# A change to a kernel

A Trainium2 kernel in Tile. Each change is traced through the code before it is run; then its result is given, and at the end why.

## The inputs

From the reference program:

~~~python
D_MODEL = 1024
BATCH = 1
SEQ = 128
DEPTH = 1
DEC_BATCH = 1
DEC_SEQ = 512
PAST_LEN = 128
GRID_W = 64
N_HEADS = 8
N_KV_HEADS = 2
HEAD_DIM = 128
KV_REP = N_HEADS // N_KV_HEADS
ATTN_W = N_HEADS * HEAD_DIM
KV_W = N_KV_HEADS * HEAD_DIM
ROPE_THETA = 10000.0
Q_BLOCK = 128
CONV_W = D_MODEL
CONV_K = 3
D_INNER = 2 * D_MODEL
SSD_HEADDIM = 64
N_SSD_HEADS = D_INNER // SSD_HEADDIM
N_SSD_GROUPS = 8
SSD_HPG = N_SSD_HEADS // N_SSD_GROUPS
D_STATE = 128
SSD_CONV_DIM = D_INNER + 2 * N_SSD_GROUPS * D_STATE
CHUNK = 128
D_FF = -(-8 * D_MODEL // 768) * 256
N_BRANCH = 3
IN_SIZES = (ATTN_W, KV_W, KV_W, CONV_W, CONV_W, CONV_W, D_INNER, SSD_CONV_DIM, 2 * N_SSD_HEADS, N_BRANCH * D_MODEL)
IN_DIM = sum(IN_SIZES)
EPS = 1e-6
kernel_name = 'hybrid_gated_attn_conv_ssd_diffusion_step'
_drawn_inputs = setup_inputs
def setup_inputs(seed: int = 0) -> dict:
    key = jax.random.key(seed)
    ks = iter(jax.random.split(key, 40))
    f32 = jnp.float32
    def nrm(shape, scale):
        return jax.random.normal(next(ks), shape, f32) * scale
    dt0 = jnp.exp(jax.random.uniform(next(ks), (DEPTH, 2, N_SSD_HEADS), f32, np.log(1e-3), np.log(1e-1)))
    return {
        'x_prompt': nrm((BATCH, SEQ, D_MODEL), 1.0),
        'x_sample': nrm((DEC_BATCH, DEC_SEQ, D_MODEL), 1.0),
        'c': nrm((DEC_BATCH, D_MODEL), 1.0),
        'cache_k': nrm((DEC_BATCH, DEPTH, PAST_LEN, N_KV_HEADS, HEAD_DIM), 1.0),
        'cache_v': nrm((DEC_BATCH, DEPTH, PAST_LEN, N_KV_HEADS, HEAD_DIM), 1.0),
        'state_ssd': nrm((DEC_BATCH, DEPTH, 2, N_SSD_HEADS, SSD_HEADDIM, D_STATE), 0.1),
        'c_ctx': nrm((D_MODEL,), 1.0),
        'ada_w': nrm((DEPTH, D_MODEL, 6 * D_MODEL), 0.5 * D_MODEL ** -0.5),
        'ada_b': nrm((DEPTH, 6 * D_MODEL), 0.02),
        'norm1_g': 1.0 + nrm((DEPTH, D_MODEL), 0.02),
        'norm2_g': 1.0 + nrm((DEPTH, D_MODEL), 0.02),
        'w_in': nrm((DEPTH, D_MODEL, IN_DIM), D_MODEL ** -0.5),
        'q_norm_g': 1.0 + nrm((DEPTH, HEAD_DIM), 0.02),
        'k_norm_g': 1.0 + nrm((DEPTH, HEAD_DIM), 0.02),
        'w_attn_o': nrm((DEPTH, ATTN_W, D_MODEL), ATTN_W ** -0.5),
        'conv_w': nrm((DEPTH, CONV_K, CONV_W), CONV_K ** -0.5),
        'w_conv_o': nrm((DEPTH, CONV_W, D_MODEL), CONV_W ** -0.5),
        'ssd_conv_w': nrm((DEPTH, CONV_K, SSD_CONV_DIM), CONV_K ** -0.5),
        'ssd_conv_b': nrm((DEPTH, SSD_CONV_DIM), 0.02),
        'ssd_dt_bias': dt0 + jnp.log(-jnp.expm1(-dt0)),
        'ssd_a_log': jnp.log(jax.random.uniform(next(ks), (DEPTH, 2, N_SSD_HEADS), f32, 1.0, 16.0)),
        'ssd_d': 1.0 + nrm((DEPTH, N_SSD_HEADS), 0.1),
        'ssd_norm_g': 1.0 + nrm((DEPTH, D_INNER), 0.02),
        'w_ssd_o': nrm((DEPTH, D_INNER, D_MODEL), D_INNER ** -0.5),
        'w_merge': nrm((DEPTH, D_MODEL, D_MODEL), D_MODEL ** -0.5),
        'ffn_w1': nrm((DEPTH, D_MODEL, 2 * D_FF), D_MODEL ** -0.5),
        'ffn_w2': nrm((DEPTH, D_FF, D_MODEL), D_FF ** -0.5),
    }
def setup_inputs(seed=0):
    import zlib
    import numpy as np
    out = dict(_drawn_inputs(seed))
    spreads = {}
    factors = {'cache_k': 8.0,
     'cache_v': 8.0,
     'state_ssd': 3.678,
     'norm2_g': 8.0,
     'q_norm_g': 8.0,
     'k_norm_g': 8.123,
     'ssd_d': 8.0,
     'ssd_norm_g': 21.422}
    for name, (base, spread) in spreads.items():
        noise = np.random.default_rng([zlib.crc32(name.encode()), seed]).standard_normal(out[name].shape)
        drawn = base * np.exp(spread * noise) if base else spread * noise
        out[name] = __import__('jax').numpy.asarray(drawn.astype(out[name].dtype))
    for name, factor in factors.items():
        out[name] = (out[name] * factor).astype(out[name].dtype)
    return out
~~~

## The kernel

This version passes the check below. Parts that the changes do not touch are left out, as marked.

~~~python
from contextlib import ExitStack, contextmanager
import numpy as np
import concourse.bass as bass
import concourse.tile as tile
from concourse import mybir
from concourse._compat import with_exitstack
F32 = mybir.dt.float32
F32R = mybir.dt.float32r
AF = mybir.ActivationFunctionType
ALU = mybir.AluOpType
AX = mybir.AxisListType
P = 128
D = 1024
KB = D // P
NLAT = 512
NCTX = 128
T = NLAT + NCTX
NT = T // P
HT = T // 2
# ... lines 20 to 24 left out
HP = 64
NS = 128
GW = HPG * HP
DFF = 2816
EPS = 1e-6
SCALE = HD ** -0.5
# ... lines 31 to 37 stand in the diff
C_SIN = C_COS + 4 * P
C_END = C_SIN + 4 * P
def f32(t):
    return t.bitcast(F32)
class Op:
    def __init__(self, hi, lo):
        self.hi, self.lo = hi, lo
    def __getitem__(self, i):
        return Op(self.hi[i], self.lo[i])
class Weights:
    def __init__(self, tiles):
# ... lines 49 to 54 stand in the diff
        self.tile = pool.tile
@with_exitstack
def layer_kernel(
    ctx: ExitStack,
    tc: tile.TileContext,
    consts, xF, cF, crows, cols, ada1, ada2, rows, w_dt, w_k, w_v, w_q, w_cv, w_x, w_bc, w_z,
    w_gt, w_ao, w_co, w_so, w_mg, w_f1, w_f2, cacheKT, cacheV, state,
    outF, new_k, new_v, new_s,
):
    nc = tc.nc
    pe, act, dve, pool = nc.tensor, nc.scalar, nc.vector, nc.gpsimd
    mult, add, sub = ALU.mult, ALU.add, ALU.subtract
    uid = [0]
    def nm(s):
        uid[0] += 1
        return f"{s}_{uid[0]}"
    const = ctx.enter_context(tc.tile_pool(name="const", bufs=1))
    hpool = ctx.enter_context(tc.tile_pool(name="hpool", bufs=2 * KB))
    wp = ctx.enter_context(tc.tile_pool(name="wp", bufs=2))
    fs = ctx.enter_context(tc.tile_pool(name="fs", bufs=8))
    dr = ctx.enter_context(tc.tile_pool(name="dr", bufs=1, space=bass.MemoryType.DRAM))
    def slot(p=None, tag="s", dt=F32, bufs=None):
        kw = {} if bufs is None else {"bufs": bufs}
        return (p or fs).tile([P, T], dt, tag=tag, name=nm(tag), **kw)
# ... lines 79 to 86 left out
    pv_ = {}
    for k, n in (("ab", 48), ("n1", 8), ("n2", 8), ("xcw", 96), ("xcb", 32), ("cw", 24), ("sg", 16)):
        pv_[k] = par[:, o:o + n]
        o += n
    rws = const.tile([P, rows.shape[0]], F32, name="rws")
    gq, gk = rws[:, 0:128], rws[:, 128:256]
# ... lines 93 to 97 left out
    A1 = const.tile([P, KB, 2], F32, name="A1")
    A2 = const.tile([P, KB, 2], F32, name="A2")
    ssq = const.tile([P, NT, NG], F32, name="ssq")
    D_o = dr.tile([NHEAD, P, T], F32, name="D_o")
    D_c = dr.tile([KB, P, T], F32, name="D_c")
# ... lines 103 to 108 stand in the diff
    def mx():
        return psums[-1].tile([P, 512], F32, tag="mx", name=nm("mx"), bufs=8 - 2 * psums[-1].n_acc)
    @contextmanager
    def psum(n_acc):
        with tc.tile_pool(name=nm("psum"), bufs=2, space=bass.MemoryType.PSUM) as p:
            psums.append(PsumPool(p, n_acc))
            yield
            psums.pop()
    def split(hi_t, lo_t, src, scale=None):
        if scale is None:
            act.copy(hi_t, src)
            dve.tensor_tensor(lo_t, src, f32(hi_t), op=sub)
        else:
            act.mul(hi_t, src, scale)
            dve.scalar_tensor_tensor(lo_t, src, scale, f32(hi_t), op0=mult, op1=sub)
        return Op(hi_t, lo_t)
    def wtiles(shape):
        out = []
        for tag in ("wh", "wl"):
# ... lines 128 to 130 left out
            out.append(t[:, :n].rearrange(f"p ({names}) -> p {names}", **dict(zip("abc", shape))))
        return Op(*out)
    def wraw(src, a, b, n=256):
        t = wp.tile([P, 4, 256], F32, tag="wr", name=nm("wr"), bufs=3)
        nc.sync.dma_start(t[:, :b - a, :n], src[:, a:b])
        return t[:, :b - a, :n]
    def wload(src, k=KB, n=256, urgent=True):
        out = []
        for a in range(0, k, 4):
            b = min(a + 4, k)
            raw, w = wraw(src, a, b, n), wtiles((b - a, n))
            with ExitStack() as pr:
                if urgent:
                    pr.enter_context(tc.high_priority())
                split(w.hi, w.lo, raw)
            out.append(w)
        return Weights(out)
    def qraw(src, a):
        t = wp.tile([P, 2, 4, P], F32, tag="wr", name=nm("wr"), bufs=3)
        nc.sync.dma_start(t, src[:, a])
        return t
    def qload(src):
        out = []
        for a in range(2):
            raw, w = qraw(src, a), wtiles((2, 4, P))
# ... lines 156 to 162 stand in the diff
        w = [wtiles((2, 4, P)) for _ in range(4)]
        with tc.high_priority():
            pool.tensor_tensor(s31[:, 1], r0[:, 1], r1[:, 1], op=add)
            pool.tensor_tensor(s31[:, 0], r0[:, 0], r0[:, 1], op=add)
            pool.tensor_tensor(s24[:, 0], s31[:, 1], r0[:, 0], op=add)
            pool.tensor_tensor(s24[:, 1], s24[:, 0], r1[:, 0], op=add)
            split(w[0].hi[:, 0], w[0].lo[:, 0], r0[:, 0])
            split(w[0].hi[:, 1], w[0].lo[:, 1], s24[:, 0])
            split(w[1].hi, w[1].lo, s31)
            split(w[2].hi, w[2].lo, r1)
            split(w[3].hi[:, 0], w[3].lo[:, 0], s24[:, 1])
        return w
    def sunit(src, forms, uv):
        w = sload(src)
        a, b, c, d = (mx()[:, :HT] for _ in range(4))
        u, v = uv[:, 0], uv[:, 1]
        def product(out, q, form, more=False):
            for i in range(KB // 2):
                l, x = w[q // 2][:, q % 2, i], forms[form][i]
                for j, (y, z) in enumerate(((l.hi, x.hi), (l.hi, x.lo), (l.lo, x.hi))):
                    pe.matmul(out, y, z, start=not more and i == 0 and j == 0, stop=i == KB // 2 - 1 and j == 2,
                              skip_group_check=True)
        def first(f, *args, **kw):
            with tc.high_priority():
                f(*args, **kw)
        def quarters(g):
            product(a, 0, "B11")
            first(act.copy, u, a)
            product(b, 1, "T2")
            first(dve.tensor_tensor, u, u, b, op=sub)
            product(c, 2, "T3")
            first(dve.tensor_tensor, v, c, u, op=sub)
            product(d, 3, "T1")
            first(dve.tensor_tensor, g[:, 3], v, d, op=sub)
            product(a, 4, "B21", True)
            product(c, 5, "T4", True)
            first(dve.tensor_tensor, g[:, 2], c, u, op=sub)
            product(d, 6, "B22", True)
# ... lines 201 to 206 stand in the diff
        pe.matmul(out, l.lo, r.hi, start=False, stop=stop)
    def bank(ps, e):
        return ps[e][:, :HT] if isinstance(ps, tuple) else ps[:, e, :HT]
    def fblock(ps, w, m, b, k, halves=(0, 1), first=True, last=True, start=0):
        for i in range(start, k):
            l = w[:, i, m * P:(m + 1) * P]
            for j, (x, y) in enumerate(((l.hi, b[i].hi), (l.hi, b[i].lo), (l.lo, b[i].hi))):
                for e in halves:
                    pe.matmul(bank(ps, e), x, y[:, e * HT:(e + 1) * HT], start=first and i == 0 and j == 0,
                              stop=last and i == k - 1 and j == 2)
    def fparts(ps, w, m):
        fblock(ps, w, m, h, KB // 2, last=False)
        yield
        fblock(ps, w, m, h, KB, first=False, start=KB // 2)
    def flat(ps):
        return ps.rearrange("p a b -> p (a b)")[:, :T]
    def hv(ps):
        return ps[:, :, :HT]
    def v2(t):
        return t.rearrange("p (a b) -> p a b", a=2)
    def tblock(out, b, blk, w, n=256):
        for i in range(KB):
            mm3(out, b[i][:, blk * P:(blk + 1) * P], w[:, i, :n], i == 0, i == KB - 1)
    def rms_scale(dst, src, n, tmp_pool):
        t = tmp_pool.tile(list(src.shape), F32, tag="rms", name=nm("rms"))
        dve.tensor_scalar(t, src, 1.0 / n, EPS, op0=mult, op1=add)
        pool.tensor_tensor(dst, t, half[:src.shape[0], :src.shape[1]], op=ALU.pow)
    def rowcast(rs, parts, tmp):
        pr = acc()
        lo, hi = parts[0][0], parts[-1][0] + parts[-1][1]
# ... lines 237 to 253 left out
    with tc.tile_pool(name="start", bufs=10) as sp, psum(2):
# ... lines 255 to 267 left out
        act.activation(th, cf, AF.Tanh, scale=0.5)
# ... lines 269 to 281 left out
        def modulation_split(k):
# ... lines 283 to 285 left out
            for i in range(0, KB, 4):
                split(ah[:, i:i + 4], al[:, i:i + 4], aw[:, i:i + 4])
            aws[k] = Op(ah, al)
        def modulation(k):
            pm, w = mx(), aws.pop(k)
            n = 4 if k in ADA_SPLIT else 2
            for i in range(KB):
                if k in ADA_SPLIT:
                    pe.matmul(pm[:n, :256], cr4[:, i, :], w.hi[:, i, :], start=i == 0, stop=False)
                    pe.matmul(pm[:n, :256], cr4[:, i, :], w.lo[:, i, :], start=False, stop=i == KB - 1)
# ... lines 296 to 298 left out
            act.copy(rows1[k][:n, :], pm[:n, :256])
        def modulated(k):
            pt = mx()
# ... lines 302 to 304 left out
            dve.tensor_tensor(mod1[:, k], pt[:, :4].rearrange("p (e s) -> p e s", s=2),
                              pv_["ab"][:, k:16:8].unsqueeze(2).to_broadcast([P, 2, 2]), op=add)
            dve.tensor_scalar(A1[:, k], mod1[:, k, 1], 1.0, pv_["n1"][:, k:k + 1], op0=add, op1=mult)
            hk = slot(sp, "sq", bufs=3)
            for s, (a, n) in enumerate(SEGS):
# ... lines 310 to 315 stand in the diff
            if k + 1 < KB and k + 1 not in aws:
                modulation_load(k + 1)
            if k + 1 in ADA_SPLIT:
                modulation_split(k + 1)
            if k == 1:
# ... lines 321 to 329 left out
    nlc = const.tile([P, NT, W64], F32, name="nlc")
    eas = const.tile([P, NT, W64], F32, name="eas")
    dte = const.tile([P, NT, W64], F32, name="dte")
    cd = const.tile([P, NT, W64], F32, name="cd")
    cw2 = const.tile([P, 128], F32, name="cw2")
    dve.tensor_scalar(cw2[:, :96], pv_["xcw"], 0.5, None, op0=mult)
    dve.tensor_scalar(cw2[:, 96:], pv_["xcb"], 0.5, None, op0=mult)
    def decays():
        N = NT * W64
        c3 = lambda x: x.rearrange("p (c n) -> p c n", n=W64)
        w = wload(w_dt, n=W64)
        ps = acc()
        for i in range(KB):
            l = w[:, i, :W64]
            for j, (x, y) in enumerate(((l.hi, h[i].hi), (l.hi, h[i].lo), (l.lo, h[i].hi))):
# ... lines 345 to 375 left out
        yield
        pa = mx()
        dirs = lambda x, d: x.rearrange("p (c g d r) -> p c g d r", d=2, g=NG, c=NT)[:, :, :, d, :]
        for d, tri in ((0, tri_f), (1, tri_b)):
            for c in range(NT):
                pe.matmul(dirs(pa[:, :N], d)[:, c], tri, dirs(v, d)[:, c], start=True, stop=True)
        dve.tensor_copy(acs, pa[:, :N])
        pt = mx()
        pe.matmul(pt[:, :N], ones, v, start=True, stop=True)
        dve.tensor_copy(tot, pt[:, :N])
        yield
# ... lines 387 to 389 left out
        dve.tensor_tensor(tot, tot, acs, op=sub)
# ... lines 391 to 394 left out
        dve.tensor_tensor(flat2(nlc), q, acs, op=sub)
        at = acc()
        for t in range(NT):
            pe.transpose(flat(at)[:W64, t * P:(t + 1) * P], acs[:, t * W64:(t + 1) * W64], ident)
        asb = slot()
# ... lines 400 to 438 stand in the diff
            dve.scalar_tensor_tensor(t[:, a + 1:a + n], x[:, a:a + n - 1], w0, t[:, a + 1:a + n], op0=mult, op1=add)
            dve.scalar_tensor_tensor(t[:, a:a + n - 1], x[:, a + 1:a + n], w2, t[:, a:a + n - 1], op0=mult, op1=add)
# ... lines 441 to 452 stand in the diff
        nc.sync.dma_start(cs, consts[:, C_COS:])
        cos = lambda t: cs[:, t * P:(t + 1) * P]
        sin = lambda t: cs[:, (4 + t) * P:(5 + t) * P]
        NKT = T + P
        kT = [Op(ap.tile([P, NKT], F32R, name=nm("kh"), bufs=1), ap.tile([P, NKT], F32R, name=nm("kl"), bufs=1))
              for _ in range(NKV)]
        vv = Op(ap.tile([P, 6, 256], F32R, name="vh", bufs=1), ap.tile([P, 6, 256], F32R, name="vl", bufs=1))
        def heads_norm_rope(w, g, store=None, out=None, eager=False):
            raw = ap.tile([P, NT, 256], F32, tag="raw", name=nm("raw"))
            out.append(raw)
            s = ap.tile([P, 2 * NT], F32, tag="ss", name=nm("ss"))
            r = ap.tile([P, 2 * NT], F32, tag="rr", name=nm("rr"))
            def norm(ts):
                c = slice(2 * ts[0], 2 * ts[-1] + 2)
                rms_scale(r[:, c], s[:, c], HD, ap)
                for t in ts:
                    for j in range(2):
                        x = raw[:, t, j * P:(j + 1) * P]
                        dve.scalar_tensor_tensor(x, x, r[:, 2 * t + j:2 * t + j + 1], g, op0=mult, op1=mult)
                if store is not None and ts[-1] == NT - 1:
                    nc.sync.dma_start(store, raw[:, NT - 1, :])
                for t in ts:
                    if t < 4:
                        rope(t)
            def rope(t):
                x = raw[:, t, :].rearrange("p (h d) -> p h d", h=2)
                y = ap.tile([P, 2, P], F32, tag="tmp", name=nm("rot"), bufs=3)
                xv = x.rearrange("p h (i two) -> p h i two", two=2)
                yv = y.rearrange("p h (i two) -> p h i two", two=2)
                sv = sin(t).rearrange("p (i two) -> p i two", two=2)
                for e in range(2):
                    dve.tensor_tensor(yv[:, :, :, e], xv[:, :, :, 1 - e],
                                      sv[:, :, e].unsqueeze(1).to_broadcast([P, 2, 64]), op=mult)
                dve.tensor_tensor(x, x, cos(t).unsqueeze(1).to_broadcast([P, 2, P]), op=mult)
                dve.tensor_tensor(x, x, y, op=add)
            for t in range(NT):
                pq = mx()
                tblock(pq[:, :256], h, t, w)
                sq = ap.tile([P, 256], F32, tag="tmp", name=nm("sq"), bufs=3)
                act.copy(raw[:, t, :], pq[:, :256])
                for j in range(2):
                    act.activation(sq[:, j * P:(j + 1) * P], raw[:, t, j * P:(j + 1) * P], AF.Square,
                                   accum_out=s[:, 2 * t + j:2 * t + j + 1])
                if eager:
                    norm([t])
                yield
            if not eager:
                norm(range(NT))
        def heads_T(raw, j, pieces):
            pt = acc()
            for t in range(NT):
                pe.transpose(flat(pt)[:, t * P:(t + 1) * P], raw[:, t, j * P:(j + 1) * P], ident)
            for dst, a, n in pieces:
                split(dst.hi, dst.lo, flat(pt)[:, a:a + n])
        kraw = []
        run(heads_norm_rope(wload(w_k), gk, new_k, kraw, True))
        wv = wload(w_v, urgent=False)
        for t in range(NT):
            pq = mx()
            tblock(pq[:, :256], h, t, wv)
            split(vv.hi[:, t, :], vv.lo[:, t, :], pq[:, :256])
            if t == NT - 1:
                vo = ap.tile([P, 256], F32, tag="tmp", name="vo", bufs=3)
                dve.tensor_copy(vo, pq[:, :256])
                nc.sync.dma_start(new_v, vo)
        cv = ap.tile([P, 256], F32, tag="tmp", name="cv", bufs=3)
        nc.sync.dma_start(cv, cacheV)
        split(vv.hi[:, 5, :], vv.lo[:, 5, :], cv)
        def scores(head, qT, qb):
# ... lines 522 to 528 stand in the diff
                for l, r, first, last in ((q.hi, kT[g].hi, True, False), (q.hi, kT[g].lo, False, False),
                                          (q.lo, kT[g].hi, False, True)):
                    for e in range(2):
                        pe.matmul(ps[:, e, :HT], l, r[:, P + e * HT:P + (e + 1) * HT], start=first, stop=last)
                sc, po, ax = hv(ps), v2(pr), AX.XY
            else:
                nk = P
                mm3(ps[:, 0, :P], q, kT[g][:, :P], True, True)
                sc, po, ax = ps[:, 0, :P], pr[:, :P], AX.X
            dve.tensor_reduce(m[:, 0:1], sc, op=ALU.max, axis=ax, negate=True)
            dve.tensor_scalar(m[:, 1:2], m[:, 0:1], SCALE, None, op0=mult)
            act.activation(po, sc, AF.Exp, bias=m[:, 1:2], scale=SCALE, accum_out=m[:, 2:3])
            dve.reciprocal(m[:, 3:4], m[:, 2:3])
            act.mul(pr[:, :nk], pr[:, :nk], m[:, 3:4])
            return pr[:, :nk]
        def probs_T(pr):
            pt = acc()
            for i in range(pr.shape[1] // P):
                pe.transpose(flat(pt)[:, i * P:(i + 1) * P], pr[:, i * P:(i + 1) * P], ident)
            return flat(pt)[:, :pr.shape[1]]
        class Head:
            def __init__(self, head, qT):
                self.head, self.qT, self.g = head, qT, head // (NHEAD // NKV)
            def score(self, qb):
                self.pr = getattr(self, "pr", {})
                self.pr[qb] = scores(self.head, self.qT, qb)
            def turn(self, qb):
                pt = probs_T(self.pr.pop(qb))
                if qb == 4:
                    self.cT = Op(ap.tile([P, P], F32R, tag="cTh", name=nm("cTh"), bufs=1),
                                 ap.tile([P, P], F32R, tag="cTl", name=nm("cTl"), bufs=1))
# ... lines 560 to 569 stand in the diff
                if qb == 1:
# ... lines 571 to 578 stand in the diff
                else:
                    pc = mx()
                    mm3(pc[:, :P], v[:, 4, :], self.cT, True, True)
                    act.copy(self.ob[:, NLAT:], pc[:, :P])
                    nc.sync.dma_start(D_o[self.head], self.ob)
        def q_T(raw, j):
            qT = Op(slot(ap, "qh", F32R, 3), slot(ap, "ql", F32R, 3))
            heads_T(raw, j, ((qT, 0, T),))
            return qT
        def keys_T(j):
            heads_T(kraw[0], j, ((kT[j][:, P:P + NLAT], 0, NLAT), (kT[j][:, :P], NLAT, P)))
            ck = ap.tile([P, P], F32, tag="ck", name=nm("ck"), bufs=1)
            nc.sync.dma_start(ck, cacheKT[j])
            split(kT[j].hi[:, T:], kT[j].lo[:, T:], ck)
        raws = {0: []}
        for n, _ in enumerate(heads_norm_rope(wload(w_q[0]), gq, None, raws[0], True)):
# ... lines 595 to 626 stand in the diff
                    assert i // 2 in done
                    heads.append(Head(i, q_T(raws[i // 2][0], i % 2)))
# ... lines 629 to 641 stand in the diff
            for wsrc, names in ((w_x[g], ("x0", "x1")), (w_bc[g], ("B", "C"))):
                w = wload(wsrc)
                for m, name in enumerate(names):
                    blk = 2 * g + m if name[0] == "x" else (16 + g if name == "B" else 24 + g)
                    ps = acc()
                    fblock(ps, w, m, h, KB)
                    xr, t, th = slot(), slot(gp, name), slot()
                    act.copy(v2(xr), hv(ps))
                    act.activation(v2(t), hv(ps), AF.Identity, bias=cw2[:, 96 + blk:97 + blk],
                                   scale=cw2[:, 3 * blk + 1:3 * blk + 2])
                    shifts(t, xr, cw2[:, 3 * blk:3 * blk + 1], cw2[:, 3 * blk + 2:3 * blk + 3])
                    act.activation(th, t, AF.Tanh)
                    dve.scalar_tensor_tensor(t, th, 1.0, t, op0=add, op1=mult)
                    out[name] = t
                    yield
            w = wload(w_z[g])
            zs = out["z"] = gp.tile([P, NT, GW], F32, tag="zs", name=nm("zs"))
            for t in range(NT):
                pz = mx()
                tblock(pz[:, :GW], h, t, w)
                th = gp.tile([P, GW], F32, tag="zt", name=nm("zt"))
                act.activation(th, pz[:, :GW], AF.Tanh, scale=0.5)
                dve.scalar_tensor_tensor(zs[:, t, :], th, 1.0, pz[:, :GW], op0=add, op1=mult)
                if t % 2:
                    yield
            yield
        def heads(t):
# ... lines 669 to 804 left out
    ph = ctx.enter_context(tc.tile_pool(name="ph", bufs=27))
# ... lines 806 to 810 left out
    def split_slots(raw, pl, scale=None, tag="s"):
        return split(slot(pl, tag, F32R), slot(pl, tag, F32R), raw, scale)
    def load_op(src, pl, tag="s"):
# ... lines 814 to 840 left out
        for _ in range(n):
# ... lines 842 to 849 left out
    def load_set(i):
        src, k0 = sets[i][:2]
# ... lines 852 to 856 left out
        if (br, k) not in gates:
# ... lines 858 to 862 left out
    for n, (i, mt) in enumerate(order):
        _, _, wo, br = sets[i]
# ... lines 865 to 895 left out
    run(mods)
    g1, sh2, sc2, g2 = (mod2[:, 8 * i:8 * i + 8, :] for i in range(4))
    modulation_pool.close()
    ff = ctx.enter_context(tc.tile_pool(name="ff", bufs=2))
    def quads():
        return ff.tile([P, 4, HT], F32, tag="g4", name=nm("g4"), bufs=4)
    x1 = []
    for k in range(KB):
        xr = slot(ph)
        nc.sync.dma_start(xr, xF[:, k, :])
        x1.append(xr)
    BLKS = ([(0, P, 0), (P, P, 1), (2 * P, HT - 2 * P, 2)], [(HT, P, 0), (HT + P, P, 1), (HT + 2 * P, HT - 2 * P, 2)])
    def gated_add(dst, ps, gcol, k, halves):
        for e, a, n, s in PIECES:
            if e in halves:
                dve.scalar_tensor_tensor(dst[:, a:a + n], bank(ps, e)[:, a - e * HT:a - e * HT + n], gcol[:, k, s:s + 1],
                                         dst[:, a:a + n], op0=mult, op1=add)
    def merge_half(e):
        sl = slice(e * HT, (e + 1) * HT)
        sq = slot(ph)
        for mt in range(4):
            w = wload(w_mg[mt])
            for m in range(2):
                k = 2 * mt + m
                ps = acc()
                fblock(ps, w, m, mops, KB, halves=(e,))
                gated_add(x1[k], ps, g1, k, (e,))
                q = slot() if k else sq
                act.activation(q[:, sl], x1[k][:, sl], AF.Square)
# ... lines 925 to 933 stand in the diff
        rr = rstd_row(sq, BLKS[e], pt2, fs)
        names = ("B11", "B21") if e == 0 else ("B12", "B22")
        for n in names:
            hf[n], forms[n] = quads(), [None] * 4
        for i in range(KB // 2):
            for n, k in zip(names, (i, i + 4)):
                t, y = slot(), hf[n][:, i]
                for f, a, c, s in PIECES:
                    if f == e:
                        x = t[:, a:a + c]
                        dve.scalar_tensor_tensor(x, x1[k][:, a:a + c], A2[:, k, s:s + 1], rr[:, a:a + c], op0=mult, op1=mult)
# ... lines 945 to 966 stand in the diff
    def hidden(i, raws):
        aops[i] = [split_slots(t, fs) for t in raws]
    sq0 = list(merge_half(0))[-1]
    second = merge_half(1)
    for n in range(2):
        next(second)
    norm_half(0, sq0)
    sq1 = list(second)[-1]
    wg, wu = qload(w_f1[0, 0]), qload(w_f1[1, 0])
    pss = [acc() for _ in range(4)]
    for n, (w, m) in enumerate(((wg, 0), (wg, 1), (wu, 0), (wu, 1))):
# ... lines 978 to 984 stand in the diff
    for ps in pss[:2]:
        th = slot(ph)
        act.activation(v2(th), hv(ps), AF.Tanh, scale=0.5)
        dve.scalar_tensor_tensor(v2(th), v2(th), 1.0, hv(ps), op0=add, op1=mult)
        ths.append(th)
    for th, ps in zip(ths, pss[2:]):
        dve.scalar_tensor_tensor(v2(th), v2(th), 0.5, hv(ps), op0=mult, op1=mult)
    hidden(0, ths)
    banks.close()
    ctx.enter_context(psum(0))
    def ff_gate(i):
        g, th = quads(), quads()
        uv = v2(slot(ph))
        a = sunit(w_f1[0, i], forms, uv)(g)
        act.activation(th[:, 0], a, AF.Tanh, scale=0.5)
        act.activation(th[:, 1:], g[:, 1:], AF.Tanh, scale=0.5)
# ... lines 1001 to 1003 left out
    def ff_up(i, th):
        g = quads()
        uv = v2(slot(ph))
        a = sunit(w_f1[1, i], forms, uv)(g)
# ... lines 1008 to 1010 left out
        hidden(i, (t[:, :T], t[:, T:]))
# ... lines 1012 to 1014 left out
        for mt in range(4):
# ... lines 1016 to 1054 left out
def _wt(w, n=256):
    k, m = w.shape
    return np.ascontiguousarray(w.reshape(k // P, P, m // n, n).transpose(2, 1, 0, 3))
def _quarters(w):
    t = _wt(w)
    return t.reshape(*t.shape[:2], 2, 4, 2, P).transpose(0, 1, 2, 4, 3, 5)
def _colblk(v):
    return np.ascontiguousarray(v.reshape(-1, P).T)
_INS = ["consts", "xF", "cF", "crows", "cols", "ada1", "ada2", "rows", "w_dt", "w_k", "w_v", "w_q", "w_cv", "w_x",
        "w_bc", "w_z", "w_gt", "w_ao", "w_co", "w_so", "w_mg", "w_f1", "w_f2", "cacheKT", "cacheV", "state"]
_OUTS = [((KB, P, T), "float32"), ((P, 256), "float32"), ((P, 256), "float32"), ((NG, P, 2 * GW), "float32")]
def _layout(i):
# ... lines 1067 to 1071 left out
    o = {"q": 0, "k": 1024, "v": 1280, "cb": 1536, "z": 4608, "xs": 6656, "B": 8704, "C": 9728, "dt": 10752,
         "g": 10816}
    sl = lambda k, n, s=0: w[:, o[k] + s:o[k] + s + n]
    bc = np.concatenate([np.concatenate([sl("B", NS, g * NS), sl("C", NS, g * NS)], axis=1) for g in range(NG)], axis=1)
    xcw = a["ssd_conv_w"][0]
    f1 = a["ffn_w1"][0]
    gdr = lambda v: np.moveaxis(v.reshape(*v.shape[:-1], NG, HPG), -3, -2)
    d = {
        "consts": _consts(),
        "xF": x.T.reshape(KB, P, T).transpose(1, 0, 2),
        "cF": cc.reshape(2, KB, P).transpose(2, 1, 0),
        "crows": cc,
        "cols": np.concatenate([
            _colblk(a["ada_b"][0]), _colblk(a["norm1_g"][0]), _colblk(a["norm2_g"][0]),
            xcw.reshape(3, 32, P).transpose(2, 1, 0).reshape(P, 96), _colblk(a["ssd_conv_b"][0]),
            a["conv_w"][0].reshape(3, KB, P).transpose(2, 1, 0).reshape(P, 24), _colblk(a["ssd_norm_g"][0])], axis=1),
        "ada1": _wt(ada[:, :2 * D].reshape(D, 2, KB, P).transpose(0, 2, 1, 3).reshape(D, 2 * D)),
        "ada2": ada[:, 2 * D:].T.reshape(32, P, D),
        "rows": np.concatenate([a["q_norm_g"][0], a["k_norm_g"][0], gdr(a["ssd_dt_bias"][0]).reshape(-1),
                                gdr(a["ssd_a_log"][0]).reshape(-1), a["ssd_d"][0]]),
        "w_dt": _wt(gdr(sl("dt", 64).reshape(D, 2, 32)).reshape(D, 64), 64)[0],
# ... lines 1093 to 1103 stand in the diff
        "w_mg": _wt(a["w_merge"][0]),
        "w_f1": _quarters(f1).reshape(2, 11, P, 2, 2, 4, P),
        "w_f2": _wt(a["ffn_w2"][0]),
        "cacheKT": a["cache_k"][0, 0].transpose(1, 2, 0),
        "cacheV": a["cache_v"][0, 0].reshape(P, 256),
        "state": a["state_ssd"][0, 0].reshape(2, NG, HPG, HP, NS).transpose(1, 4, 0, 2, 3).reshape(NG, NS, 2, GW),
    }
    return {k: np.ascontiguousarray(d[k]) for k in _INS}
def kernel(**inputs):
    import concourse.bacc as bacc
    from concourse.bass_utils import run_bass_kernel_spmd
    nc = bacc.Bacc("TRN2", target_bir_lowering=False, num_devices=1, dynamic_dma_scratch_size=1024)
    arrays, args = {}, []
    for name, arr in _layout(inputs).items():
        arrays[f"in_{name}_dram"] = arr
        args.append(nc.dram_tensor(f"in_{name}_dram", arr.shape, mybir.dt.from_np(arr.dtype), kind="ExternalInput").ap())
    for i, (shape, dtype) in enumerate(_OUTS):
        args.append(nc.dram_tensor(f"out_{i}_dram", shape, mybir.dt.from_np(np.dtype(dtype)), kind="ExternalOutput").ap())
# ... lines 1122 to 1125 left out
    yt = y.reshape(D, T).T
    y_sample = np.ascontiguousarray(yt[:NLAT])[None]
    y_prompt = np.ascontiguousarray(yt[NLAT:])[None]
    new_k = nk.reshape(1, 1, NCTX, NKV, HD)
    new_v = nv.reshape(1, 1, NCTX, NKV, HD)
    new_s = np.ascontiguousarray(ns.reshape(NG, NS, 2, HPG, HP).transpose(2, 0, 3, 4, 1)).reshape(
        1, 1, 2, NG * HPG, HP, NS)
    return y_prompt, y_sample, new_k, new_v, new_s
~~~

## The check

Each version is built for the chip and then run in the instruction-level simulator with its race detector on. The run must end, and the outputs must be finite and agree with the reference within bounds. A version can fail by a data race, a semaphore race, a deadlock, NaN or inf, wrong values, a read of memory that it has not written, or a refusal by the build. The simulator fills memory that was never written with NaN and refuses most reads of bytes that still belong to an earlier tile. Tile gives a tile its slot at its first write; tiles of one tag take their slots in the order in which the code first writes them, while other ready work may be reordered; a deadlock over slots is found when the kernel is built. The race detector takes semaphore waits and drains, with what follows from them, as order. Queue order serves between TensorE's matmuls and transposes, except in the row-tile case below; on another engine it does not order a compute instruction's write after an earlier compute instruction's read, whatever the distance. It also counts as data races, when nothing orders them, two engines on one PSUM bank and 32-partition quadrant, reads included; two matmuls from different row tiles of one tiling mode into one bank and quadrant; and two Pool instructions in which different Q7 cores both read or both write the same 16 partitions, the cores being counted from each operand's start partition. A wait on an engine's compute instruction covers its earlier compute instructions. Most reads of SBUF or PSUM bytes last written under another tensor's name are refused, padding included.

## Change 1, to the kernel above

~~~diff
--- before.py
+++ after.py
@@ -31,7 +31,6 @@
 SEGS = ((0, NLAT), (NLAT, NCTX))
 PIECES = ((0, 0, HT, 0), (1, HT, NLAT - HT, 0), (1, NLAT, NCTX, 1))
 FF_PARTS = ((0, 1), (2, 3), (4, 5), (6, 7), (8, 9), (10,))
-ATT_FILL = 2
 ADA_SPLIT = (3, 5)
 C_ID, C_U, C_L, C_ONE, C_MF, C_MB = (i * P for i in range(6))
 C_COS = 6 * P
@@ -49,6 +48,9 @@
         self.tiles = tiles
     def __getitem__(self, i):
         return self.tiles[i[1] // 4][i[0], i[1] % 4, i[2]]
+class Quarters(Weights):
+    def __getitem__(self, i):
+        return self.tiles[i[1] // 4][i[0], i[2].start // P, i[1] % 4]
 class PsumPool:
     def __init__(self, pool, n_acc):
         self.pool, self.n_acc = pool, n_acc
@@ -103,6 +105,7 @@
     D_y = dr.tile([16, P, T], F32, name="D_y")
     D_a = dr.tile([64, T], F32, name="D_a")
     D_g = dr.tile([3 * KB, P, T], F32, name="D_g")
+    D_h = dr.tile([KB, P, T], F32, name="D_h")
     psums = []
     def acc():
         return psums[-1].tile([P, 2, 512], F32, tag="acc", name=nm("acc"), bufs=psums[-1].n_acc)
@@ -156,7 +159,7 @@
             with tc.high_priority():
                 split(w.hi, w.lo, raw)
             out.append(w)
-        return out
+        return Quarters(out)
     def sload(src):
         r0, r1 = qraw(src, 0), qraw(src, 1)
         s31, s24 = (wp.tile([P, 2, 4, P], F32, tag="ws", name=nm("ws"), bufs=2) for _ in range(2))
@@ -201,6 +204,22 @@
             first(dve.tensor_tensor, g[:, 1], u, d, op=add)
             return a
         return quarters
+    def half_op(p, tag, bufs=None):
+        t = slot(p, tag, F32R, bufs)
+        return Op(t[:, :HT], t[:, HT:])
+    def sum_forms(forms, quarter, new):
+        for n in ("T1", "T2", "T3", "T4"):
+            forms[n] = [None] * 4
+        for i in range(KB // 2):
+            b11, b12, b21, b22 = (quarter(n, i) for n in ("B11", "B12", "B21", "B22"))
+            t12, t34 = v2(slot()), v2(slot())
+            pool.tensor_tensor(t12[:, 0], b11, b12, op=sub)
+            pool.tensor_tensor(t12[:, 1], t12[:, 0], b22, op=add)
+            pool.tensor_tensor(t34[:, 0], b12, b22, op=sub)
+            pool.tensor_tensor(t34[:, 1], b21, t12[:, 1], op=sub)
+            for n, t in (("T1", t12[:, 0]), ("T2", t12[:, 1]), ("T3", t34[:, 0]), ("T4", t34[:, 1])):
+                forms[n][i] = new()
+                split(forms[n][i].hi, forms[n][i].lo, t)
     def mm3(out, l, r, start, stop):
         pe.matmul(out, l.hi, r.hi, start=start, stop=False)
         pe.matmul(out, l.hi, r.lo, start=False, stop=False)
@@ -310,6 +329,7 @@
                 act.activation(hk[:, a:a + n], xs[k][:, a:a + n], AF.Identity, scale=A1[:, k, s:s + 1],
                                bias=mod1[:, k, 0, s:s + 1])
             split(h[k].hi, h[k].lo, hk)
+            nc.sync.dma_start(D_h[k], hk)
         for k in range(KB):
             if k not in aws:
                 modulation_load(k)
@@ -400,39 +420,12 @@
         act.copy(asb[:W64, :], flat(at)[:W64, :])
         nc.sync.dma_start(D_a, asb[:W64, :])
     def gate_proj(br, mt):
-        w = wload(w_gt[br, mt])
+        w = qload(w_gt[br, mt])
         for m in range(2):
             g, ps = slot(), acc()
             yield from fparts(ps, w, m)
             act.activation(v2(g), hv(ps), AF.Tanh, scale=0.5)
             nc.sync.dma_start(D_g[KB * br + 2 * mt + m], g)
-            yield
-    def conv_proj(i):
-        us, ts = [], []
-        w = wload(w_cv[1, i])
-        for m in range(2):
-            ps, u = acc(), slot()
-            yield from fparts(ps, w, m)
-            act.copy(v2(u), hv(ps))
-            us.append(u)
-            yield
-        w = wload(w_cv[2, i])
-        wc = pv_["cw"]
-        for m in range(2):
-            blk, u = 2 * i + m, us[m]
-            ps, t = acc(), slot()
-            yield from fparts(ps, w, m)
-            dve.tensor_tensor(v2(u), v2(u), hv(ps), op=mult)
-            act.mul(t, u, wc[:, 3 * blk + 1:3 * blk + 2])
-            shifts(t, u, wc[:, 3 * blk:3 * blk + 1], wc[:, 3 * blk + 2:3 * blk + 3])
-            ts.append(t)
-            yield
-        w = wload(w_cv[0, i])
-        for m in range(2):
-            ps = acc()
-            yield from fparts(ps, w, m)
-            dve.tensor_tensor(v2(ts[m]), v2(ts[m]), hv(ps), op=mult)
-            nc.sync.dma_start(D_c[2 * i + m], ts[m])
             yield
     def shifts(t, x, w0, w2):
         for a, n in SEGS:
@@ -441,12 +434,76 @@
     def run(gen):
         for _ in gen:
             pass
+    GATES = [(br, mt) for br in range(3) for mt in range(4)]
+    PLAIN, SPARE = GATES[:2], GATES[10:]
+    with tc.tile_pool(name="pj", bufs=2) as pj, psum(1):
+        def quads():
+            return pj.tile([P, 4, HT], F32, tag="g4", name=nm("g4"), bufs=6)
+        def rows_of(g):
+            return g.rearrange("p q n -> p (q n)")
+        forms = {"B11": [x[:, :HT] for x in h[:4]], "B12": [x[:, HT:] for x in h[:4]],
+                 "B21": [x[:, :HT] for x in h[4:]], "B22": [x[:, HT:] for x in h[4:]]}
+        hf = []
+        for k in range(KB):
+            t = slot(pj, "hf", bufs=KB)
+            nc.sync.dma_start(t, D_h[k])
+            hf.append(t)
+        def halves(n, i):
+            e = int(n[2]) - 1
+            return hf[i + 4 * (n[1] == "2")][:, e * HT:(e + 1) * HT]
+        def gate_store(br, mt, g):
+            for m in range(2):
+                nc.sync.dma_start(D_g[KB * br + 2 * mt + m], rows_of(g)[:, m * T:(m + 1) * T])
+        def plain_gate(br, mt):
+            w, g = qload(w_gt[br, mt]), quads()
+            for m in range(2):
+                ps = mx(), mx()
+                fblock(ps, w, m, h, KB)
+                for e in range(2):
+                    act.activation(g[:, 2 * m + e], bank(ps, e), AF.Tanh, scale=0.5)
+            gate_store(br, mt, g)
+        def sproj(src):
+            g = quads()
+            return sunit(src, forms, v2(slot(pj, "uv")))(g), g
+        def gate_unit(br, mt):
+            a, g = sproj(w_gt[br, mt])
+            act.activation(g[:, 0], a, AF.Tanh, scale=0.5)
+            act.activation(g[:, 1:], g[:, 1:], AF.Tanh, scale=0.5)
+            gate_store(br, mt, g)
+        def conv_units(i):
+            wc = pv_["cw"]
+            a, u = sproj(w_cv[1, i])
+            act.copy(u[:, 0], a)
+            yield
+            a, x = sproj(w_cv[2, i])
+            dve.tensor_tensor(u[:, 0], u[:, 0], a, op=mult)
+            dve.tensor_tensor(u[:, 1:], u[:, 1:], x[:, 1:], op=mult)
+            t = quads()
+            for m in range(2):
+                blk, sl = 2 * i + m, slice(m * T, (m + 1) * T)
+                act.mul(rows_of(t)[:, sl], rows_of(u)[:, sl], wc[:, 3 * blk + 1:3 * blk + 2])
+                shifts(rows_of(t)[:, sl], rows_of(u)[:, sl], wc[:, 3 * blk:3 * blk + 1], wc[:, 3 * blk + 2:3 * blk + 3])
+            yield
+            a, x = sproj(w_cv[0, i])
+            dve.tensor_tensor(t[:, 0], t[:, 0], a, op=mult)
+            dve.tensor_tensor(t[:, 1:], t[:, 1:], x[:, 1:], op=mult)
+            for m in range(2):
+                nc.sync.dma_start(D_c[2 * i + m], rows_of(t)[:, m * T:(m + 1) * T])
+            yield
+        plain_gate(*PLAIN[0])
+        sum_forms(forms, halves, lambda: half_op(pj, "T", 16))
+        plain_gate(*PLAIN[1])
+        todo = [x for x in GATES if x not in PLAIN + SPARE]
+        dec = decays()
+        for i in range(4):
+            for _ in conv_units(i):
+                next(dec, None)
+                if todo:
+                    gate_unit(*todo.pop(0))
+        run(dec)
     def spare_work():
-        for i in range(4):
-            yield from conv_proj(i)
-        for br in range(3):
-            for mt in range(4):
-                yield from gate_proj(br, mt)
+        for x in SPARE:
+            yield from gate_proj(*x)
     spare = spare_work()
     with tc.tile_pool(name="att", bufs=2) as ap, psum(3):
         cs = ap.tile([P, 8 * P], F32, name="cs", bufs=1)
@@ -522,7 +579,7 @@
             g = head // (NHEAD // NKV)
             q = qT[:, qb * P:(qb + 1) * P]
             ps = acc()
-            pr = slot(ap, "pr")
+            pr = slot(ap, "pr", bufs=4)
             m = ap.tile([P, 4], F32, tag="m", name=nm("m"), bufs=4)
             if qb < 4:
                 nk = T
@@ -560,10 +617,11 @@
                     split(self.cT.hi, self.cT.lo, pt)
                     return
                 if qb % 2 == 0:
-                    self.pT = Op(ap.tile([P, NT, 256], F32R, tag="pTh", name=nm("pTh")),
+                    self.pT = getattr(self, "pT", {})
+                    self.pT[qb // 2] = Op(ap.tile([P, NT, 256], F32R, tag="pTh", name=nm("pTh")),
                                  ap.tile([P, NT, 256], F32R, tag="pTl", name=nm("pTl")))
-                i = qb % 2
-                split(self.pT.hi[:, :, i * P:(i + 1) * P], self.pT.lo[:, :, i * P:(i + 1) * P],
+                i, pT = qb % 2, self.pT[qb // 2]
+                split(pT.hi[:, :, i * P:(i + 1) * P], pT.lo[:, :, i * P:(i + 1) * P],
                       pt.rearrange("p (s q) -> p s q", q=P))
             def values(self, qb):
                 v = vv[:, :, self.g * HD:(self.g + 1) * HD]
@@ -571,8 +629,9 @@
                     self.po, self.ob = mx(), slot()
                 if qb < 4:
                     if qb % 2:
+                        pT = self.pT.pop(qb // 2)
                         for s in range(NT):
-                            mm3(self.po[:, (qb - 1) * P:(qb + 1) * P], v[:, s if s < 4 else 5, :], self.pT[:, s, :],
+                            mm3(self.po[:, (qb - 1) * P:(qb + 1) * P], v[:, s if s < 4 else 5, :], pT[:, s, :],
                                 s == 0, s == NT - 1)
                         if qb == 3:
                             act.copy(self.ob[:, :NLAT], self.po)
@@ -595,32 +654,22 @@
             if n in (1, 3):
                 keys_T(n // 2)
         def between():
-            dec = decays()
             for i in range(1, 4):
                 raws[i] = []
                 while i > 1 and i not in ready:
-                    yield from more()
-                yield from heads_norm_rope(wload(w_q[i]), gq, None, raws[i])
+                    yield
+                for t, _ in enumerate(heads_norm_rope(wload(w_q[i]), gq, None, raws[i])):
+                    yield
+                    if t < NT - 1:
+                        yield
                 done.add(i)
-                if i == 1:
-                    yield from more()
-                    next(dec)
-                    yield
-                    next(dec)
-                if i == 2:
-                    next(dec)
-                    yield from more()
-                    run(dec)
             while True:
-                yield from more()
-        def more():
-            next(spare, None)
-            yield
+                yield
         ready, done = set(), set()
         fill = between()
         heads = [Head(0, q_T(raws[0][0], 0)), Head(1, q_T(raws[0][0], 1))]
         seq = [(i, qb) for i in range(NHEAD) for qb in range(5)]
-        for n in range(len(seq) + 2):
+        for n in range(len(seq) + 4):
             if n < len(seq):
                 i, qb = seq[n]
                 if qb == 0 and i >= 2:
@@ -629,13 +678,11 @@
                     ready.add(i // 2 + 1)
                 heads[i].score(qb)
             next(fill)
-            if n % ATT_FILL == 0:
-                next(spare, None)
-            if 2 <= n:
+            if 4 <= n:
+                i, qb = seq[n - 4]
+                heads[i].values(qb)
+            if 2 <= n <= len(seq) + 1:
                 i, qb = seq[n - 2]
-                heads[i].values(qb)
-            if 1 <= n <= len(seq):
-                i, qb = seq[n - 1]
                 heads[i].turn(qb)
     with tc.tile_pool(name="ssd", bufs=2) as gp, psum(2):
         def group_proj(g, out):
@@ -925,9 +972,6 @@
                 if k:
                     dve.tensor_tensor(sq[:, sl], sq[:, sl], q[:, sl], op=add)
                 yield sq if k == KB - 1 else None
-    def half_op(p, tag):
-        t = slot(p, tag, F32R)
-        return Op(t[:, :HT], t[:, HT:])
     forms = {}
     hf = {}
     def norm_half(e, sq):
@@ -945,22 +989,9 @@
                         act.activation(y[:, a - e * HT:a - e * HT + c], x, AF.Identity, bias=sh2[:, k, s:s + 1])
                 forms[n][i] = half_op(hpool, "h")
                 split(forms[n][i].hi, forms[n][i].lo, y)
-    def sum_forms():
-        for n in ("T1", "T2", "T3", "T4"):
-            forms[n] = [None] * 4
-        for i in range(KB // 2):
-            b11, b12, b21, b22 = (hf[n][:, i] for n in ("B11", "B12", "B21", "B22"))
-            t12, t34 = v2(slot()), v2(slot())
-            pool.tensor_tensor(t12[:, 0], b11, b12, op=sub)
-            pool.tensor_tensor(t12[:, 1], t12[:, 0], b22, op=add)
-            pool.tensor_tensor(t34[:, 0], b12, b22, op=sub)
-            pool.tensor_tensor(t34[:, 1], b21, t12[:, 1], op=sub)
-            for n, t in (("T1", t12[:, 0]), ("T2", t12[:, 1]), ("T3", t34[:, 0]), ("T4", t34[:, 1])):
-                forms[n][i] = half_op(ph, "s")
-                split(forms[n][i].hi, forms[n][i].lo, t)
     def plain_half(ps, w, m, e):
         for i in range(KB):
-            l, x = w[i // 4][:, m, i % 4], forms[("B11", "B21", "B12", "B22")[2 * e + i // 4]][i % 4]
+            l, x = w[:, i, m * P:(m + 1) * P], forms[("B11", "B21", "B12", "B22")[2 * e + i // 4]][i % 4]
             for j, (y, z) in enumerate(((l.hi, x.hi), (l.hi, x.lo), (l.lo, x.hi))):
                 pe.matmul(ps[:, e, :HT], y, z, start=i == 0 and j == 0, stop=i == KB - 1 and j == 2)
     aops = {}
@@ -978,7 +1009,7 @@
         plain_half(pss[n], w, m, 0)
         if n == 1:
             norm_half(1, sq1)
-    sum_forms()
+    sum_forms(forms, lambda n, i: hf[n][:, i], lambda: half_op(ph, "s"))
     for n, (w, m) in enumerate(((wg, 0), (wg, 1), (wu, 0), (wu, 1))):
         plain_half(pss[n], w, m, 1)
     ths = []
@@ -1093,11 +1124,11 @@
         "w_k": _wt(sl("k", 256))[0],
         "w_v": _wt(sl("v", 256))[0],
         "w_q": _wt(sl("q", 1024)),
-        "w_cv": _wt(sl("cb", 3072)).reshape(3, 4, P, KB, 256),
+        "w_cv": _quarters(sl("cb", 3072)).reshape(3, 4, P, 2, 2, 4, P),
         "w_x": _wt(sl("xs", 2048)),
         "w_bc": _wt(bc),
         "w_z": _wt(sl("z", 2048)),
-        "w_gt": _wt(sl("g", 3072)).reshape(3, 4, P, KB, 256),
+        "w_gt": _quarters(sl("g", 3072)).reshape(3, 4, P, 2, 2, 4, P),
         "w_ao": _wt(a["w_attn_o"][0]),
         "w_co": _wt(a["w_conv_o"][0]),
         "w_so": _wt(a["w_ssd_o"][0]).reshape(4, P, 2, KB, 256).transpose(2, 0, 1, 3, 4),
~~~

### Trace

1. The hunks in order.
- `ATT_FILL` goes.
- `Quarters` subclasses `Weights`, and `qload` returns it.
- `D_h` is a new DRAM tile, and `modulated` stores `hk` to it.
- `half_op` and `sum_forms` move up with new arguments.
- `gate_proj` loads by `qload`, and `conv_proj` goes.
- A new block opens pool `pj` (tags g4 6, hf 8, uv 2, T 16) under `psum(1)`. It runs two plain gates, the sum forms, eight gate units, twelve convolution units and `decays`.
- Attention: `pr` gets 4 slots, `pT` becomes a dict, values trail by 4 and turns by 2, and `between` only does the query projections.
- The tail uses the new `sum_forms` and the new `plain_half` index.
- `w_cv` and `w_gt` are laid out by `_quarters`.

2. Layout. `_wt` of the 1024x3072 weight gives (12, 128, 8, 256). `_quarters` reshapes it to (12, 128, 2, 4, 2, 128) and transposes to [block, p, a, m, i, col]. The reshape to (3, 4, P, 2, 2, 4, P) splits 12 only. `qraw` takes `src[:, a]` = [P, 2, 4, P], matching its tile. `fblock` asks for `w[:, i, m * P:(m + 1) * P]`; `Quarters` returns `tiles[i // 4][:, m, i % 4]`. For i=5, m=1 this is tile 1, block 1, index 1, columns 128..255 of k-block 5, as required. `plain_half` resolves to its former expression.

3. Operand quarters. `norm_half` sets B11/B21 from token half 0 with k = i and i+4. The new dict has B11 = `h[:4]` with `:HT`, B21 = `h[4:]` with `:HT`, and the 12/22 forms take `HT:`. `halves("B21", 2)`: e = 0, index 2+4 = 6, columns 0..319. `halves("B12", 2)`: e = 1, index 2, columns 320..639. All agree. The output quadrant g[:, 2m+e] is the order the feed-forward part uses (`t[:, :T]`, `t[:, T:]`), and `rows_of(g)[:, m * T:(m + 1) * T]` reads the same order.

4. Is `D_h` complete before it is read? `hk` is filled over both SEGS (0..511, 512..639), then stored for each k. `nc.sync.dma_start(t, D_h[k])` reads a tracked tile, so Tile places the wait. The Trainium skill orders dependent DMAs only by a completion semaphore, and Tile supplies that from its access history. `hk` rotates over three slots, whose release now also includes the store.

5. PSUM. `psum(1)` gives acc one slot of two banks and mx six: 2+6 = 8 banks. `sunit` takes four mx, and its first result `a` is still read afterwards. The next unit's a and b take slots 5 and 6, and its c takes a slot freed by the earlier evacuation. Nothing in the first unit depends on the second, so no cycle forms. A continuation such as `product(a, 4, "B21", True)` has no start. The skill's PSUM page says a first matmul clears bits only in its own bank, and each mx is one bank, so other groups cannot clear them.

6. Does one acc slot suffice? `plain_gate` uses two mx. `decays` takes `ps = acc()` and later `at = acc()`. The latter is read by `act.copy(asb...)` at once. Lines 345 to 375 are left out, so whether a second acc opens there while the first is live cannot be seen. The visible use is sequential.

7. Slots of g4. Per convolution block the first writes are u, gate, x, t, gate, x, gate, as long as `todo` still has gates. While t is made, u, x and t are live with at most earlier gates awaiting a store; stores and products do not wait for later quads. Six suffices. Tag T: 4 forms times 4 = 16 tiles, held to the end, exactly 16. hf: 8 of 8. uv rotates by unit, each tile ending with its unit.

8. Coverage. GATES has 12 entries: two plain, `GATES[2:10]` eight, two spare. Twelve yields of `conv_units` pop the eight. Convolution: proj 1 times proj 2, tap filter per m with blk 2i+m, times proj 0, store `D_c[2 * i + m]`: the old arithmetic. `act.copy(u[:, 0], a)` supplies the quadrant that `sunit` leaves in PSUM; the product with x uses `a` for quadrant 0 and `x[:, 1:]` for the rest, so the unwritten x[:, 0] is never read. The gate writes g[:, 0] from `a` before its store.

9. Attention fill. Projection 1 yields 5 blocks plus 4 extra = 9 times, n = 0..8. At n = 9 the generator finishes, adds 1 to `done`, and yields in the wait for `ready`. Head 2 asserts at n = 10: met by one step. `ready` gets 2 at n = 10 before `next(fill)`, so projection 2 spans n = 10..18 and is done at 19; head 4 asserts at 20. Projection 3 is done at 29 and head 6 comes at 30. Exact each time.

10. Attention slots. pr lives from score n to turn n+2, three live within four slots. The first pT is written at n = 2, the second at n = 4; the third comes at n = 7, after values at n = 5 consumed the first. The fourth comes at n = 9, after values at n = 7. Two slots hold because each tile's values come two trips before the turn that takes its slot again. cT: written at n = 6, read at 8, rewritten at 11. po is live n = 5..7 of two mx; the projection uses the other at n = 6. The loop ends at n = 43 with `seq[39]`, and turn ends at n = 41 with `seq[39]`. Query slots and raw (2) are unchanged: raws[2] replaces raws[0] after its transposes.

11. Names. `quads`, `forms` and `hf` are rebound later, but the closures of the new block have all run by then; `plain_half` and `hidden` run after the rebinding. `half_op` with bufs None falls to the pool default. `spare` now has 8 steps. How the left-out SSD lines draw it is not printed, though earlier calls pass a default.

12. Engines. Pool operands in `sum_forms` are SBUF, all starting at partition 0. Each DVE op reads at most one PSUM tensor: `u[:, 0], u[:, 0], a`. All legal.

13. Space. pj needs 6·5120 + 8·2560 + 2·2560 + 16·2560 = 97,280 B per partition, plus hpool 40,960 and fs 20,480 = 158,720. wp has 12,288 + 8,192 besides wh/wl, whose slot count is in lines 128 to 130. With four each (32,768) the sum is 211,968 plus roughly 12 KB of constants, under 224 KiB less the 1 KiB scratch. The visible tail of the passing version needs 69,120 + 20,480 + 61,440 = 151,040 with the same wp, plus whatever tiles the left-out lines take. So the total cannot be formed, and this stays the chief doubt.

14. Accuracy. The seven-product scheme already serves the feed-forward, and the sums start from the unsplit `hk`, so rounding grows modestly.

15. Weighing: no printed line fails. The riskiest new access is the `D_h` reload feeding the sum forms, closed by `nc.sync.dma_start(D_h[k], hk)` after both segments are written. Remaining risks are a refusal for space, then a slot cycle on acc inside the unseen part of `decays`. The forecast is a pass.

Verdict before the run: it passes the check (chance of passing: 77 in 100).

### Result

The version passed the check.

## Why change 1 passed

A near version deadlocked:

~~~text
DeadlockException: Deadlock detected!
Tile acc_162_884 (needed by I-885, InstMatmult from kernel.py::366) is waiting for a slot of tag 'acc' of pool 'psum_83'.
Tile wh_216_1251 (needed by I-1265, InstTensorCopy from kernel.py::122) is waiting for a slot of tag 'wh' of pool 'wp' (bufs=4); all of that tag's slots are held by wh_157_874, wh_160_880, wh_212_1247, wh_214_1249.
Tile wr_246_1512 (needed by I-1513, InstDMACopy from kernel.py::153) is waiting for a slot of tag 'wr' of pool 'wp' (bufs=3); all of that tag's slots are held by wr_209_1243, wr_226_1369, wr_227_1371.
[cut]
~~~

From that version to this one:

~~~diff
--- before.py
+++ after.py
@@ -437,5 +437,5 @@
     GATES = [(br, mt) for br in range(3) for mt in range(4)]
     PLAIN, SPARE = GATES[:2], GATES[10:]
-    with tc.tile_pool(name="pj", bufs=2) as pj, psum(0):
+    with tc.tile_pool(name="pj", bufs=2) as pj, psum(1):
         def quads():
             return pj.tile([P, 4, HT], F32, tag="g4", name=nm("g4"), bufs=6)
@@ -618,8 +618,9 @@
                     return
                 if qb % 2 == 0:
-                    self.pT = Op(ap.tile([P, NT, 256], F32R, tag="pTh", name=nm("pTh")),
+                    self.pT = getattr(self, "pT", {})
+                    self.pT[qb // 2] = Op(ap.tile([P, NT, 256], F32R, tag="pTh", name=nm("pTh")),
                                  ap.tile([P, NT, 256], F32R, tag="pTl", name=nm("pTl")))
-                i = qb % 2
-                split(self.pT.hi[:, :, i * P:(i + 1) * P], self.pT.lo[:, :, i * P:(i + 1) * P],
+                i, pT = qb % 2, self.pT[qb // 2]
+                split(pT.hi[:, :, i * P:(i + 1) * P], pT.lo[:, :, i * P:(i + 1) * P],
                       pt.rearrange("p (s q) -> p s q", q=P))
             def values(self, qb):
@@ -629,6 +630,7 @@
                 if qb < 4:
                     if qb % 2:
+                        pT = self.pT.pop(qb // 2)
                         for s in range(NT):
-                            mm3(self.po[:, (qb - 1) * P:(qb + 1) * P], v[:, s if s < 4 else 5, :], self.pT[:, s, :],
+                            mm3(self.po[:, (qb - 1) * P:(qb + 1) * P], v[:, s if s < 4 else 5, :], pT[:, s, :],
                                 s == 0, s == NT - 1)
                         if qb == 3:
~~~

The change moves `decays` into a scope where every other product uses `mx()`: `plain_gate` asks for `mx(), mx()` and `sunit` takes four. `decays` still calls `acc()` twice in its printed lines, and `acc()` sets `bufs=psums[-1].n_acc`. The rule comes from the code and the message: a tag with no slot can never serve a first write.

With `psum(0)` in the near version, `n_acc` is 0, so `acc_162_884` had nothing to wait for. The message lists no holder for it. It follows directly after `wh_157_874` and `wh_160_880`, which fits `w = wload(w_dt, n=W64)` followed by `ps = acc()`. Line 366 is therefore likely the first matmul of `decays`. Those weights were never consumed, so they held two of the four `wh` slots. Two later `wh` tiles held the rest, and the raw `wr` tiles backed up behind them.

`with tc.tile_pool(name="pj", bufs=2) as pj, psum(1):` gives one two-bank `acc` slot and 8 - 2 = 6 `mx` slots, which is 8 banks. The printed uses are one at a time: `ps` in the first segment, and `at`, which `act.copy(asb[:W64, :], flat(at)[:W64, :])` reads. The old kernel ran `decays` inside attention under `psum(3)`, with three `acc` slots.

On a chip. No chip run of this version is shown, and a pass in the simulator leaves that open.

The trace in hindsight. The forecast was right. Step 6 decided it, by asking whether one `acc` slot serves `decays`; step 5 counted the banks as 2 + 6 = 8. 

Step 5's "slots 5 and 6" is a guess, since two plain gates take eight `mx` tiles first. Step 6 rested on the left-out middle of `decays`, step 11 on unseen draws of `spare`, and step 13 on an assumed four `wh` and `wl` slots and rough constants. The message confirms four for `wh` only.

Recounted and holding: 97,280, 158,720 and 211,968 bytes, 9 fill yields per projection, 8 spare steps. The pass settles the space doubt, the `acc` doubt and, in the simulator, accuracy.

To carry over. When a generator is moved into another PSUM scope, check each tag it allocates against the slot count that scope gives; a count passed as `n_acc` may be zero for a tag the moved code still uses.
